# A change to a kernel

A Trainium2 kernel in Tile for eight cores. Each change is traced through the code before it is run; then its result is given, and at the end why.

## The reference

~~~python
import jax, jax.numpy as jnp
from jax import lax
import numpy as np
D_MODEL = 1024
BATCH = 1
SEQ = 256
DEPTH = 2
GRID_W = 64
N_FOURIER_GROUPS = 4
FOURIER_GROUP_DIM = D_MODEL // 8
FOURIER_WIDTH = N_FOURIER_GROUPS * FOURIER_GROUP_DIM
CHUNK = 128
N_GATE_GROUPS = 4
GATE_GROUP_DIM = D_MODEL // 8
GATE_WIDTH = N_GATE_GROUPS * GATE_GROUP_DIM
AB_IN_WIDTH = FOURIER_WIDTH + 2 * GATE_WIDTH
AB_OUT_WIDTH = FOURIER_WIDTH + GATE_WIDTH
HEAD_DIM = 128
N_HEADS = D_MODEL // HEAD_DIM
N_KV_HEADS = 2
KV_GROUP = N_HEADS // N_KV_HEADS
QKV_WIDTH = (N_HEADS + 2 * N_KV_HEADS) * HEAD_DIM
Q_BLOCK = 128
ROPE_THETA = 10000.0
ROPE_FREQS_PER_AXIS = HEAD_DIM // 4
D_FF = ((8 * D_MODEL // 3 + 255) // 256) * 256
EPS = 1e-6
N_EVEN = (DEPTH + 1) // 2
N_ODD = DEPTH // 2
kernel_name = "hybrid_fourier_gmlp_axial_gqa_macaron_encoder"
def rmsnorm(x, g):
    xf = x.astype(jnp.float32)
    y = xf * lax.rsqrt(jnp.mean(xf * xf, axis=-1, keepdims=True) + EPS)
    return (y * g.astype(jnp.float32)).astype(x.dtype)
def swiglu(h, w_gate, w_up, w_down):
    return (jax.nn.silu(h @ w_gate) * (h @ w_up)) @ w_down
def fourier_gating_mixer(h, w_in, v_norm, w_s, b_s, w_out):
    B, S, _ = h.shape
    z = h @ w_in
    f = z[..., :FOURIER_WIDTH].reshape(B, S, N_FOURIER_GROUPS, FOURIER_GROUP_DIM)
    f = jnp.fft.fft2(f.astype(jnp.float32), axes=(1, 3), norm="ortho").real
    f = f.astype(h.dtype).reshape(B, S, FOURIER_WIDTH)
    uv = jax.nn.gelu(z[..., FOURIER_WIDTH:])
    u = uv[..., :GATE_WIDTH]
    v = rmsnorm(uv[..., GATE_WIDTH:].reshape(B, S, N_GATE_GROUPS, GATE_GROUP_DIM), v_norm)
    vc = v.reshape(B, S // CHUNK, CHUNK, N_GATE_GROUPS, GATE_GROUP_DIM)
    s = jnp.einsum('gpq,bcqgd->bcpgd', w_s, vc) + b_s.T[None, None, :, :, None]
    gated = u * s.reshape(B, S, GATE_WIDTH)
    return jnp.concatenate([f, gated], axis=-1) @ w_out
def axial_rope_tables(S):
    rows = S // GRID_W
    row_idx = jnp.broadcast_to(jnp.arange(rows)[:, None], (rows, GRID_W)).reshape(S)
    col_idx = jnp.broadcast_to(jnp.arange(GRID_W)[None, :], (rows, GRID_W)).reshape(S)
    inv_freq = ROPE_THETA ** (-jnp.arange(ROPE_FREQS_PER_AXIS, dtype=jnp.float32) / ROPE_FREQS_PER_AXIS)
    ang = jnp.concatenate([row_idx.astype(jnp.float32)[:, None] * inv_freq[None, :],
                           col_idx.astype(jnp.float32)[:, None] * inv_freq[None, :]], axis=-1)
    return jnp.cos(ang), jnp.sin(ang)
def apply_rope(x, cos, sin):
    B, S, H, D = x.shape
    xp = x.astype(jnp.float32).reshape(B, S, H, D // 2, 2)
    x0, x1 = xp[..., 0], xp[..., 1]
    c = cos[None, :, None, :]
    s = sin[None, :, None, :]
    y = jnp.stack([x0 * c - x1 * s, x0 * s + x1 * c], axis=-1)
    return y.reshape(B, S, H, D).astype(x.dtype)
def axial_gqa(h, w_qkv, q_norm, k_norm, w_o):
    B, S, _ = h.shape
    qkv = h @ w_qkv
    q = qkv[..., :N_HEADS * HEAD_DIM].reshape(B, S, N_HEADS, HEAD_DIM)
    k = qkv[..., N_HEADS * HEAD_DIM:(N_HEADS + N_KV_HEADS) * HEAD_DIM].reshape(B, S, N_KV_HEADS, HEAD_DIM)
    v = qkv[..., (N_HEADS + N_KV_HEADS) * HEAD_DIM:].reshape(B, S, N_KV_HEADS, HEAD_DIM)
    cos, sin = axial_rope_tables(S)
    q = apply_rope(rmsnorm(q, q_norm), cos, sin) * (HEAD_DIM ** -0.5)
    k = apply_rope(rmsnorm(k, k_norm), cos, sin)
    nb = S // Q_BLOCK
    qb = q.reshape(B, nb, Q_BLOCK, N_KV_HEADS, KV_GROUP, HEAD_DIM).transpose(1, 0, 2, 3, 4, 5)
    def block(q_blk):
        sc = jnp.einsum('bqkgd,bskd->bkgqs', q_blk, k, preferred_element_type=jnp.float32)
        p = jax.nn.softmax(sc, axis=-1)
        return jnp.einsum('bkgqs,bskd->bqkgd', p.astype(v.dtype), v)
    o = lax.map(block, qb)
    o = o.transpose(1, 0, 2, 3, 4, 5).reshape(B, S, N_HEADS * HEAD_DIM)
    return o @ w_o
def setup_float32(seed: int = 0) -> dict:
    key = jax.random.key(0)
    ks = jax.random.split(key, 24)
    f32 = jnp.float32
    def w(k, shape, fan_in):
        return jax.random.normal(k, shape, f32) * (fan_in ** -0.5)
    def gain(k, shape):
        return 1.0 + 0.02 * jax.random.normal(k, shape, f32)
    return {
        "x": jax.random.normal(ks[0], (BATCH, SEQ, D_MODEL), f32),
        "ffn1_norm": gain(ks[1], (DEPTH, D_MODEL)),
        "ffn1_w_gate": w(ks[2], (DEPTH, D_MODEL, D_FF), D_MODEL),
        "ffn1_w_up": w(ks[3], (DEPTH, D_MODEL, D_FF), D_MODEL),
        "ffn1_w_down": w(ks[4], (DEPTH, D_FF, D_MODEL), D_FF),
        "mix_norm": gain(ks[5], (DEPTH, D_MODEL)),
        "ab_w_in": w(ks[6], (N_EVEN, D_MODEL, AB_IN_WIDTH), D_MODEL),
        "ab_v_norm": gain(ks[7], (N_EVEN, N_GATE_GROUPS, GATE_GROUP_DIM)),
        "ab_w_s": w(ks[8], (N_EVEN, N_GATE_GROUPS, CHUNK, CHUNK), CHUNK),
        "ab_b_s": gain(ks[9], (N_EVEN, N_GATE_GROUPS, CHUNK)),
        "ab_w_out": w(ks[10], (N_EVEN, AB_OUT_WIDTH, D_MODEL), AB_OUT_WIDTH),
        "attn_w_qkv": w(ks[11], (N_ODD, D_MODEL, QKV_WIDTH), D_MODEL),
        "attn_q_norm": gain(ks[12], (N_ODD, HEAD_DIM)),
        "attn_k_norm": gain(ks[13], (N_ODD, HEAD_DIM)),
        "attn_w_o": w(ks[14], (N_ODD, N_HEADS * HEAD_DIM, D_MODEL), N_HEADS * HEAD_DIM),
        "ffn2_norm": gain(ks[15], (DEPTH, D_MODEL)),
        "ffn2_w_gate": w(ks[16], (DEPTH, D_MODEL, D_FF), D_MODEL),
        "ffn2_w_up": w(ks[17], (DEPTH, D_MODEL, D_FF), D_MODEL),
        "ffn2_w_down": w(ks[18], (DEPTH, D_FF, D_MODEL), D_FF),
        "final_norm": gain(ks[19], (D_MODEL,)),
    }
def reference_float32(x, ffn1_norm, ffn1_w_gate, ffn1_w_up, ffn1_w_down, mix_norm,
              ab_w_in, ab_v_norm, ab_w_s, ab_b_s, ab_w_out,
              attn_w_qkv, attn_q_norm, attn_k_norm, attn_w_o,
              ffn2_norm, ffn2_w_gate, ffn2_w_up, ffn2_w_down, final_norm):
    for layer in range(DEPTH):
        x = x + 0.5 * swiglu(rmsnorm(x, ffn1_norm[layer]), ffn1_w_gate[layer],
                             ffn1_w_up[layer], ffn1_w_down[layer])
        h = rmsnorm(x, mix_norm[layer])
        i = layer // 2
        if layer % 2 == 0:
            x = x + fourier_gating_mixer(h, ab_w_in[i], ab_v_norm[i], ab_w_s[i],
                                         ab_b_s[i], ab_w_out[i])
        else:
            x = x + axial_gqa(h, attn_w_qkv[i], attn_q_norm[i], attn_k_norm[i], attn_w_o[i])
        x = x + 0.5 * swiglu(rmsnorm(x, ffn2_norm[layer]), ffn2_w_gate[layer],
                             ffn2_w_up[layer], ffn2_w_down[layer])
    return rmsnorm(x, final_norm)
_drawn_inputs = setup_float32
def setup_float32(seed=0):
    import zlib
    import numpy as np
    out = dict(_drawn_inputs(seed))
    spreads = {}
    factors = {'ffn1_norm': 4.815,
     'mix_norm': 3.323,
     'ab_v_norm': 7.763,
     'ab_b_s': 7.877,
     'attn_q_norm': 29.54,
     'attn_k_norm': 25.717,
     'ffn2_norm': 6.114,
     'final_norm': 8.028}
    for name, (base, spread) in spreads.items():
        noise = np.random.default_rng([zlib.crc32(name.encode()), seed]).standard_normal(out[name].shape)
        drawn = base * np.exp(spread * noise) if base else spread * noise
        out[name] = __import__('jax').numpy.asarray(drawn.astype(out[name].dtype))
    for name, factor in factors.items():
        out[name] = (out[name] * factor).astype(out[name].dtype)
    return out
def setup_inputs():
    return {k: jnp.asarray(v).astype(jnp.bfloat16) for k, v in setup_float32(0).items()}
def reference(**inputs):
    out = reference_float32(**{k: v.astype(jnp.float32) for k, v in inputs.items()})
    return jax.tree.map(lambda v: v.astype(jnp.bfloat16), out)
~~~

## The kernel

This version passes the check below. Parts that the changes do not touch are left out, as marked.

~~~python
import numpy as np
import ml_dtypes
import concourse.bass as bass
import concourse.tile as tile
from concourse import mybir
ALL = ("core_a", "core_b", "hbm")
BF = mybir.dt.bfloat16
F32 = mybir.dt.float32
I32 = mybir.dt.int32
HF = mybir.dt.float16
ACT = mybir.ActivationFunctionType
ALU = mybir.AluOpType
AX = mybir.AxisListType
ENG = mybir.EngineType
P = 128
D = 1024
KT = 8
HS = 352
NS = 2
T = 256 // NS
TO = T // 8
W = KT * TO
EPS = 1e-6
PS = 1.0 / 64
RS_K, RS_S, RS_A, RS_B, RS_C = 1587601152.0, -4.41, 3.7265551576353593, 5.507511431433243, 4.880844425134606
def input_shard_spec():
    spec = {}
    for f in ("ffn1", "ffn2"):
        spec[f + "_w_gate"] = (None, None, ALL)
        spec[f + "_w_up"] = (None, None, ALL)
        spec[f + "_w_down"] = (None, ALL, None)
    spec["attn_w_o"] = (None, ALL, None)
    return spec
def _tables():
    hf, bf = np.float16, ml_dtypes.bfloat16
# ... lines 36 to 46 left out
    sel = np.tile(np.eye(16), (8, 1))
# ... lines 48 to 52 left out
    identb = np.concatenate([ident, epsr, sel], 1)
    rows, cols = s // 64, s % 64
    inv = 10000.0 ** (-np.arange(32, dtype=np.float32) / 32)
    a = np.concatenate([rows[:, None] * inv[None], cols[:, None] * inv[None]], 1)
    cosr = np.repeat(np.cos(a), 2, 1)
    sinr = np.repeat(np.sin(a), 2, 1) * np.tile([-1.0, 1.0], 64)
    rope = np.concatenate([cosr[:128], cosr[128:], sinr[:128], sinr[128:]], 1)
    return big.astype(hf), percore.astype(hf), rope.astype(hf), identb.astype(bf)
def kernel(tc, ins, outs):
    nc = tc.nc
# ... lines 63 to 66 left out
    ident_d = nc.inline_tensor(ident_np, name="ident_tab")
    pid = nc.sync.partition_id()
    apid = nc.scalar.partition_id()
    agrp = apid // 2
    grp = pid // 2
    kv = pid // 4
    dma = nc.sync.dma_start
    adma = nc.scalar.dma_start
    with (
        tc.sbuf_pool(name="const", bufs=1) as cp,
        tc.sbuf_pool(name="wts", bufs=1) as wp,
        tc.sbuf_pool(name="act", bufs=2) as ap,
        tc.sbuf_pool(name="comm", bufs=1) as mp,
        tc.psum_pool(name="ps", bufs=1) as ps,
    ):
        rs_send = [[mp.tile([P, D], HF, name=f"rss{i}_{s}") for s in range(NS)] for i in range(2)] * 3
        rs_recv = [[mp.tile([P, D], HF, name=f"rsr{i}_{s}") for s in range(NS)] for i in range(6)]
        ag_send = [[mp.tile([P, W], HF, name=f"ags{i}_{s}") for s in range(NS)] for i in range(2)] * 3
        ag_recv = [mp.tile([P, NS, 8, KT, TO], HF, name=f"agr{i}") for i in range(5)]
        nr_send = [[mp.tile([P, TO], F32, name=f"nrs{i}_{s}") for s in range(NS)] for i in range(2)] * 3
        nr_recv = [mp.tile([P, NS, 8, TO], F32, name=f"nrr{i}") for i in range(5)]
        nc_send = [[mp.tile([TO, 1], F32, name=f"ncs{i}_{s}") for s in range(NS)] for i in range(2)]
        nc_recv = [[mp.tile([P, 1], F32, name=f"ncr{i}_{s}") for s in range(NS)] for i in range(2)]
        fin_send = [mp.tile([TO, D], HF, name=f"fs{s}") for s in range(NS)]
        fin_recv = [mp.tile([8 * TO, D], HF, name=f"fr{s}") for s in range(NS)]
        fr_send = [mp.tile([TO, 1], F32, name=f"frs{s}") for s in range(NS)]
        fr_recv = [mp.tile([8 * TO, 1], F32, name=f"frr{s}") for s in range(NS)]
        V = nc.vector
        A = nc.scalar
        warmw = cp.tile([P, 256], BF, name="warmw")
        V.memset(warmw[:], 0.0)
        nhalf = cp.tile([P, 1], F32, name="nhalf")
        nc.gpsimd.memset(nhalf[:], -0.5)
        scr = cp.tile([1, 1], F32, name="scr")
        V.memset(scr[:], 0.0)
        xt = [cp.tile([P, D], BF, name=f"xt{c}") for c in range(2)]
        identb = cp.tile([P, 2 * P + 16], BF, name="identb")
        idb = identb[:, 0:P]
        big = cp.tile([P, 1024], HF, name="big")
        rowg = cp.tile([16, P], BF, name="rowg")
        rowg2 = cp.tile([40, P], BF, name="rowg2")
        xo = cp.tile([NS * TO, D], BF, name="xo")
        dma(out=xt[0][:], in_=ins["x"][0, 0:128, :])
        adma(out=identb[:], in_=ident_d[:, :])
        adma(out=rowg[:], in_=ins["ffn1_norm"].rearrange("l (j p) -> (l j) p", p=P))
        def ffn_tiles(name, l):
            g = wp.tile([P, KT, HS], BF, name=f"{name}g{l}")
            u = wp.tile([P, KT, HS], BF, name=f"{name}u{l}")
            d = wp.tile([P, 3, D], BF, name=f"{name}d{l}")
            V.memset(d[0:32, 2, :], 0.0)
            return g, u, d
        def ffn_pieces(tiles, name, l, hd):
            g, u, d = tiles
            out = []
            for t, n in ((g, "_w_gate"), (u, "_w_up")):
                src = ins[name + n][l].rearrange("(k p) m -> p k m", p=P)
                for k in range(0, KT, 2):
                    out.append((t[:, k:k + 2, :], src[:, k:k + 2, :], 0.55))
            ds_ = ins[name + "_w_down"][l]
            for m in range(2):
                for r in range(0, 128, hd):
                    out.append((d[r:r + hd, m, :], ds_[m * 128 + r:m * 128 + r + hd, :], 0.8 * hd / 128))
            out.append((d[32:128, 2, :], ds_[256:352, :], 0.6))
            return out
        f1l0 = ffn_tiles("ffn1", 0)
        for n, (o, i, _) in enumerate(ffn_pieces(f1l0, "ffn1", 0, 128)):
            if n == 6:
                dma(out=xt[1][:], in_=ins["x"][0, 128:256, :])
            dma(out=o, in_=i)
        dma(out=xo[:], in_=ins["x"][0].rearrange("(s t) d -> s t d", s=NS)[:, bass.ds(pid * TO, TO), :])
        dma(out=rowg2[0:16, :], in_=ins["mix_norm"].rearrange("l (j p) -> (l j) p", p=P))
        dma(out=rowg2[16:32, :], in_=ins["ffn2_norm"].rearrange("l (j p) -> (l j) p", p=P))
        dma(out=rowg2[32:40, :], in_=ins["final_norm"].rearrange("(j p) -> j p", p=P))
        f2l0 = ffn_tiles("ffn2", 0)
        wf = wp.tile([P, KT, 128], BF, name="wf")
        wu = wp.tile([P, KT, 128], BF, name="wu")
        wv = wp.tile([P, KT, 128], BF, name="wv")
        wout = wp.tile([P, D], BF, name="wout")
        wsr = wp.tile([P, P], BF, name="wsr")
        wsT = wp.tile([P, P], HF, name="wsT")
        dmat = wp.tile([P, 128], HF, name="dmat")
        brow = wp.tile([1, P], BF, name="brow")
        vgain = wp.tile([P, P], BF, name="vgain")
# ... lines 150 to 158 left out
        wkqv = wp.tile([P, KT, 384], BF, name="wkqv")
        wo = wp.tile([P, D], BF, name="wo")
        gqk = cp.tile([P, 2, 128], BF, name="gqk")
        gfin = cp.tile([64, 512], BF, name="gfin")
        rope = wp.tile([P, 2, NS, 128], HF, name="rope")
# ... lines 164 to 180 left out
        def small_loads():
            adma(out=wsr[:], in_=ins["ab_w_s"][0, bass.ds(agrp, 1), :, :].rearrange("o p q -> (o p) q"))
            adma(out=dmat[:], in_=percore_d[bass.ds(apid, 1), :, :].rearrange("o p q -> (o p) q"))
            adma(out=brow[:], in_=ins["ab_b_s"][0, bass.ds(agrp, 1), :])
            vg = ins["ab_v_norm"][0].rearrange("g (h d) -> (g h) d", h=2)
            adma(out=vgain[:, 64:128], in_=vg[bass.ds(apid, 1), :].to_broadcast([P, 64]))
        def release(us):
            while queue and us > 0:
                o, i, cost = queue.pop(0)
                first = o[0:1]
                while len(first.shape) > 2:
                    first = first[:, 0]
                if cost > 0.1:
                    nc.gpsimd.memset(first[:, 0:1], 0.0)
                dma(out=o, in_=i)
                us -= cost
        ones_d = cp.tile([P, P], BF, name="ones_d")
        nc.vector.memset(ones_d[:], 1.0 / D)
        ones_b = cp.tile([P, P], BF, name="ones_b")
        nc.vector.memset(ones_b[:], 1.0)
        ones_f = cp.tile([P, P], F32, name="ones_f")
        nc.vector.memset(ones_f[:], 1.0)
        epsm = identb[:, P:2 * P]
        mm = nc.tensor.matmul
        tr = nc.tensor.transpose
        prm = ps.tile([P, 512], F32, name="prm", tag="prm")
        pr_ = [prm[:, s * 144:s * 144 + W] for s in range(NS)]
        pm_ = [prm[:, s * 144 + W:s * 144 + W + TO] for s in range(NS)]
        def table(f):
            A.activation(scr[:], scr[:], f)
        def rsqrt(*jobs):
            ch = []
            for out, m, n, p in jobs:
                y, e, q = (ap.tile([P, n], F32, name=f"nw{z}{n}")[0:p, :] for z in "yeq")
                ch.append((out, m, y, e, q))
            for out, m, y, e, q in ch:
                V.tensor_scalar(y.bitcast(I32), m.bitcast(I32), -0.5, RS_K, ALU.mult, ALU.add)
            for out, m, y, e, q in ch:
                V.scalar_tensor_tensor(e, y, RS_S, m, ALU.mult, ALU.mult)
            for out, m, y, e, q in ch:
                V.tensor_tensor(e, e, y, ALU.mult)
            for out, m, y, e, q in ch:
                V.scalar_tensor_tensor(q, e, RS_A, e, ALU.add, ALU.mult)
            for out, m, y, e, q in ch:
                V.scalar_tensor_tensor(q, q, RS_B, e, ALU.add, ALU.mult)
            for out, m, y, e, q in ch:
                V.scalar_tensor_tensor(out, q, RS_C, y, ALU.add, ALU.mult)
        ident16 = cp.tile([P, P], HF, name="ident16")
        identf = cp.tile([P, P], F32, name="identf")
        gcol = cp.tile([P, 64], F32, name="gcol")
        h0 = cp.tile([P, KT, 256], HF, name="h0")
        rr0 = cp.tile([P, 256], F32, name="rr0")
        x = [cp.tile([P, W], F32, name=f"x{s}") for s in range(NS)]
        xh = cp.tile([P, KT, 32], HF, name="xh")
        V.memset(xh[:], 0.0)
        sel32 = cp.tile([P, 32], HF, name="sel32")
        V.memset(sel32[:], 0.0)
        fsr = cp.tile([64, 512], HF, name="fsr")
        cgs = cp.tile([P, NS, 2, 128], F32, name="cgs")
        sgs = cp.tile([P, NS, 2, 128], F32, name="sgs")
        def gain(idx):
            return gcol[:, idx * 8:(idx + 1) * 8]
        GI = {"ffn1": 0, "mix": 2, "ffn2": 4, "final": 6}
        def v3(t):
            return t.rearrange("p (j t) -> p j t", j=KT)
        nsem = NS * 18 + 13
        shared = [t[:] for l in rs_recv for t in l] + [t[:] for t in ag_recv + [nr_recv[i] for i in (1, 2, 4)] + nc_recv[0] + nc_recv[1] + fin_recv + fr_recv]
        with (
            tc.collective(replica_groups=[list(range(8))], shared_outs=shared, sems=nsem) as cc,
            tc.manual_schedule(engines={ENG.PE, ENG.Activation, ENG.DVE, ENG.Pool}),
        ):
            sems = list(cc.sems)
            def a2a(dst, src):
                sem = sems.pop()
                inc = cc.remote_dma_broadcast_einops(dst, src, remote_sem=sem, rearrange="R (S p) f -> S (R p) f")
                cc.wait_inc(sem, inc, acquire=[dst])
            def gather(dst, src, pat="R p f -> S p R f"):
                sem = sems.pop()
                inc = cc.remote_dma_broadcast_einops(dst, src, remote_sem=sem, repeat=pat)
                cc.wait_inc(sem, inc, acquire=[dst])
            def h_of(i, s, k):
                return h0[:, k, s * T:(s + 1) * T] if i is None else ag_recv[i][:, s, :, k, :]
            def r_of(i, s, n):
                r = rr0[:, s * T:(s + 1) * T] if i is None else nr_recv[i][:, s].rearrange("p r t -> p (r t)")
                return r.unsqueeze(1).to_broadcast([P, n, T])
            def proj(i, s, dst, w):
                vw = dst if i is None else dst.rearrange("p (r t) -> p r t", r=8)
                for k in range(KT):
                    mm(vw, lhsT=w(k), rhs=h_of(i, s, k), start=k == 0, stop=k == KT - 1)
            st = {}
            HALF = ((0, 1), (1, 0), (3, 1), (4, 0), (5, 1))
            HALF_AG = ((1, 0), (4, 0), (0, 1), (3, 1))
            MC = (0, 128, 224)
            REL = {(i, s): (0, 0, 0) for i in range(6) for s in range(NS)}
# ... lines 275 to 283 left out
            def bank(tag, shape, dt=F32):
                return ps.tile([P] + shape, dt, name="b_" + tag, tag=tag)
            def warm(tag, n):
                t = bank(tag, [256])
                for _ in range(n):
                    mm(t[:], lhsT=warmw[:, 0:128], rhs=warmw[:], start=True, stop=True)
            def start_t(c):
                tp = [bank("pd0", [4, 128], BF)[:], prm[:, 0:256].bitcast(BF).rearrange("p (k t) -> p k t", k=4)]
                if c == 0:
                    gp = bank("pd2", [64], BF)
                    tr(gp[:, 0:16], rowg[:], identb[0:16, 0:16])
                    V.tensor_copy(gcol[:, 0:16], gp[:, 0:16])
                for k in range(KT):
                    tr(tp[k // 4][:, k % 4, :], xt[c][:, k * 128:(k + 1) * 128], idb)
                st["tp", c] = tp
            def start_sq(c):
                ssq = ap.tile([P, 1], F32, name="ssq")
                junk = ap.tile([P, D], HF, name="junk", bufs=1)
                A.activation(junk[:], xt[c][:], ACT.Square, accum_out=ssq[:])
                st["ssq", c] = ssq
            def start_h(c):
                cols = slice(c * 128, (c + 1) * 128)
                for b in range(2 - (c == 0)):
                    V.tensor_tensor(h0[:, 4 * b:4 * b + 4, cols], st["tp", c][b],
                                    gain(0)[:, 4 * b:4 * b + 4].unsqueeze(2).to_broadcast([P, 4, 128]), ALU.mult)
                if c == 0:
                    for k in range(4):
                        A.activation(h0[:, 4 + k, cols], st["tp", c][1][:, k, :], ACT.Copy, scale=gcol[:, 4 + k:5 + k])
            def start_n(c):
                ms = ap.tile([P, 1], F32, name="ms0")
                nc.gpsimd.tensor_scalar(ms[:], st["ssq", c][:], 1.0 / D, EPS, ALU.mult, ALU.add)
                rstd = ap.tile([P, 1], F32, name="rstd0")
                nc.gpsimd.tensor_tensor(rstd[:], ms[:], nhalf[:], ALU.pow)
                dg = ap.tile([P, P], F32, name="dg")
                nc.gpsimd.tensor_scalar(dg[:], identf[:], rstd[:], None, ALU.mult)
                st["dg", c] = dg
            def start_r(c, tag):
                rb = bank(tag, [P])
                mm(rb[:], lhsT=ones_f[:], rhs=st["dg", c][:], start=True, stop=True)
                A.copy(rr0[:, c * 128:(c + 1) * 128], rb[:])
            def ffn_first(w, gidx):
# ... lines 325 to 332 left out
                for pp, wt in ((pg, w[0]), (pu, w[1])):
                    for k in range(KT):
                        if k == 4:
                            if wt is w[0]:
                                start_r(0, "pd0")
                            else:
                                start_t(1)
                        for m in range(3):
                            mm(pp[m][:], lhsT=wt[:, k, MC[m]:MC[m] + 128], rhs=h_of(None, 0, k), start=k == 0, stop=k == KT - 1)
                r = rr0[:, 0:T]
                tg, sg, s2 = (ap.tile([P, 3, T], F32, name=n) for n in ("tg", "sg", "s2"))
                a = ap.tile([P, 3, T], HF, name="a")
# ... lines 345 to 370 left out
                def first():
                    reduce_x(0, 0, 0.5)
                    reduce_h(0, 0, gidx)
                down(0, 1, w, first)
                reduce_r(0, 0)
                warm("pd1", 5)
                return lambda: reduce_x(0, 1, 0.5), lambda: reduce_h(0, 1, gidx), lambda: reduce_r(0, 1)
            def gate(s, hi, w, part):
                lo, n = (0, 2) if part == "A" else (2, 1)
                pg = bank("pg" + part, [n, T])
                for m in range(n):
                    c = MC[lo + m]
                    proj(hi, s, pg[:, m, :], lambda k: w[0][:, k, c:c + 128])
                st["pg", s, part] = pg
            def gate_act(s, hi, which="AB", fin="AB"):
                if which[:1] == "A":
                    for n, dt in (("tg", F32), ("sg", F32), ("s2", F32), ("a", HF)):
                        st[n, s] = ap.tile([P, 3, T], dt, name=n)
# ... lines 389 to 399 left out
            def up(s, hi, w, m):
                if m != 1:
                    st["pu", s, m] = bank("puA" if m == 0 else "puB", [2 - m // 2, T])
                pu = st["pu", s, 0][:, m, :] if m < 2 else st["pu", s, 2][:, 0, :]
                c = MC[m]
                proj(hi, s, pu, lambda k: w[1][:, k, c:c + 128])
            def up_act(s, m, n):
                V.scalar_tensor_tensor(st["a", s][:, m:m + n, :], st["pu", s, m][:], PS, st["s2", s][:, m:m + n, :], ALU.mult, ALU.mult)
            def send(i, s, terms, scale=None, mid=None, between=None):
                out = rs_send[i][s]
                half = (i, s) in HALF
                cuts = [(c, 256) for c in range(0, D, 256)] if half else [(0, 384), (384, 384), (768, 256)]
                tags = ("pd0", "pd1", "pd2", "pgA" if i in (1, 4) else "puA")
                pds = [bank(tags[b], [n]) for b, (c, n) in enumerate(cuts)]
                last = len(terms) - 1
                for z in range(last + 1):
                    if z == 1 and between is not None:
                        between()
                    for b, (c, n) in enumerate(cuts):
                        mm(pds[b][:], lhsT=terms[z][0], rhs=terms[z][1][:, c:c + n], start=z == 0, stop=z == last)
                for b, (c, n) in enumerate(cuts):
                    o = out[:, c:c + n]
                    if b % 2:
                        if scale is None:
                            V.tensor_copy(o, pds[b][:])
                        else:
                            V.tensor_scalar(o, pds[b][:], scale, None, ALU.mult)
                    elif scale is None:
                        A.copy(o, pds[b][:])
                    else:
                        A.activation(o, pds[b][:], ACT.Copy, scale=scale)
                    if half and b % 2:
                        c = b // 2 * 512
                        a2a(rs_recv[i][s][:, c:c + 512], out[:, c:c + 512])
                    if b == 1 and mid is not None:
                        mid()
                    if b == 1 and half and s and i:
                        release(REL[i, s][0])
                if i in (1, 4) and s == 1:
                    return
                if not half:
                    a2a(rs_recv[i][s][:], out[:])
                if not (half and s and i):
                    release(REL[i, s][0])
                if (i, s) == (2, 1):
                    attn_consts(0)
            def down(i, s, w, between=None):
                send(i, s, [(st["a", s][:, m, :], w[2][:, m, :]) for m in range(3)], between=between)
            def reduce_x(i, s, scale):
                for j in range(KT):
                    mm(pr_[s][:, j * TO:(j + 1) * TO], lhsT=rs_recv[i][s][:, j * 128:(j + 1) * 128], rhs=sel32[:, 0:16], start=True, stop=True)
                V.scalar_tensor_tensor(x[s][:], pr_[s], scale / PS, x[s][:], ALU.mult, ALU.add)
                sq = ap.tile([P, W], BF, name="sq")
                A.activation(sq[:], x[s][:], ACT.Square)
                st["sq", s] = sq
            def reduce_h(i, s, gidx):
                xg = ag_send[i][s] if i < 5 else ap.tile([P, W], HF, name="xgf")
                n = 2 if (i, s) in HALF_AG else 1
                w = KT // n
                for k in range(0, KT, w):
                    V.tensor_tensor(v3(xg[:])[:, k:k + w], v3(x[s][:])[:, k:k + w], gain(gidx)[:, k:k + w].unsqueeze(2).to_broadcast([P, w, TO]), ALU.mult)
                    if i < 5:
                        gather(ag_recv[i][:, s, :, k:k + w].rearrange("p r k t -> p r (k t)"), xg[:, k * TO:(k + w) * TO])
                if i < 5:
                    release(REL[i, s][1])
# ... lines 465 to 467 left out
            def reduce_r(i, s, tag=None):
                sq = st["sq", s]
                if i in (0, 3):
                    pm = pm_[s][0:TO, 0:1]
                    mm(pm, lhsT=epsm[:, 0:TO], rhs=ones_b[:, 0:1], start=True, stop=False)
                    for j in range(KT):
                        mm(pm, lhsT=sq[:, j * TO:(j + 1) * TO], rhs=ones_d[:, 0:1], start=False, stop=j == KT - 1)
                    r = nc_send[i // 3][s]
                    V.tensor_copy(r[:], pm)
                    gather(nc_recv[i // 3][s][:], r[:], "R p f -> S (R p) f")
                else:
                    pm = pm_[s] if tag is None else bank(tag, [TO])[:]
                    mm(pm, lhsT=epsm, rhs=ones_b[:, 0:TO], start=True, stop=False)
                    for j in range(KT):
                        mm(pm, lhsT=ones_d[:], rhs=sq[:, j * TO:(j + 1) * TO], start=False, stop=j == KT - 1)
                    r = nr_send[i][s]
                    rsqrt((r[:], pm, TO, P))
                    gather(nr_recv[i][:, s], r[:])
                release(REL[i, s][2])
            def nop():
                pass
            def ffn_tail(i, s, hi, w, cbs):
                fx, fh, fr = cbs
                up(s, hi, w, 0)
                fx()
# ... lines 493 to 502 left out
            def ffn(i, hi, w, gidx, prev):
                def red(s):
                    return lambda: reduce_x(i, s, 0.5), lambda: reduce_h(i, s, gidx), lambda: reduce_r(i, s)
                for s in range(NS):
                    gate(s, hi, w, "A")
                    gate(s, hi, w, "B")
                    gate_act(s, hi)
                    ffn_tail(i, s, hi, w, prev if s == 0 else red(0))
                return red(1)
            def both(i, gidx):
# ... lines 513 to 519 left out
                warm("puA", 5)
                def fr():
                    reduce_r(i, 1)
                    if i == 4:
                        V.tensor_scalar(xh[:, :, 0:TO], v3(x[1][:]), 2 * PS, None, ALU.mult)
                return lambda: reduce_x(i, 1, 1.0), lambda: reduce_h(i, 1, gidx), fr
            def rpow(i, s):
                rcs = ap.tile([P, 1], F32, name="rcs")
                st["rcs", s] = rcs
                nc.gpsimd.tensor_tensor(rcs[:], nc_recv[i // 3][s][:], nhalf[:], ALU.pow)
            def token_cols(i, s):
                hc = ap.tile([P, KT, T], HF, name="hc")
                for k in (0, 4):
                    V.tensor_copy(hc[:, k:k + 4, :].rearrange("p k (r t) -> p r k t", r=8), ag_recv[i][:, s, :, k:k + 4, :])
                return hc
            def fourier(i, hi, gidx, prev):
                fx, fh, fr = prev
                zf = cp.tile([P, 256], HF, name="zf")
                u = cp.tile([P, 256], HF, name="ufm")
                G = [cp.tile([P, T], HF, name=f"G{s}") for s in range(2)]
                ysb, vns = [], []
                def proj_z(s):
                    pz = bank("pgB", [T])
                    proj(hi, s, pz[:], lambda k: wf[:, k, :])
                    A.copy(zf[:, s * T:(s + 1) * T], pz[:])
                def proj_v(s):
                    hc = st["hc", s]
                    pv = bank("pgA", [T])
                    for k in range(KT):
                        mm(pv[:], lhsT=hc[:, k, :], rhs=wv[:, k, :], start=k == 0, stop=k == KT - 1)
                    st["pv", s] = pv
                def proj_u(s):
                    pu = bank("pgB", [T])
                    for k in range(KT):
                        mm(pu[:], lhsT=st["hc", s][:, k, :], rhs=wu[:, k, :], start=k == 0, stop=k == KT - 1)
                    st["pu", s] = pu
                def act_v(s):
                    v = ap.tile([P, 128], F32, name="vgel")
                    A.activation(v[:], st["pv", s][:], ACT.Gelu_apprx_tanh, scale=st["rcs", s][:])
                    st["v", s] = v
                def act_q(s):
                    v = st["v", s]
                    ssv = ap.tile([P, 1], F32, name="ssv")
                    jv = ap.tile([P, 128], BF, name="jv")
                    A.activation(jv[:], v[:], ACT.Square, accum_out=ssv[:])
                    st["v", s] = (v, ssv)
                def norm_v(s):
                    v, ssv = st["v", s]
                    vr = ap.tile([P, 1], F32, name="vr")
                    nc.gpsimd.tensor_scalar(vr[:], ssv[:], 1.0 / 128, EPS, ALU.mult, ALU.add)
                    nc.gpsimd.tensor_tensor(vr[:], vr[:], nhalf[:], ALU.pow)
                    st["vr", s] = vr
                def part_n(s):
                    vn = ap.tile([P, 128], HF, name="vn")
                    V.scalar_tensor_tensor(vn[:], st["v", s][0][:], st["vr", s][:], vgain[:], ALU.mult, ALU.mult)
                    vns.append(vn)
                def act_u(s):
                    ut = ap.tile([P, 128], HF, name="ut")
                    A.activation(ut[:], st["pu", s][:], ACT.Gelu_apprx_tanh, scale=st["rcs", s][:])
                    st["ut", s] = ut
                def turn_u(s):
                    p = prm[:, 320:384].bitcast(HF) if s else bank("pd2", [128], HF)[:]
                    tr(p, st["ut", s][:], ident16[:])
                    V.tensor_copy(u[:, s * T:(s + 1) * T], p)
                def part_y(s):
                    py = bank("pd1", [128])
                    mm(py[:], lhsT=zf[:, s * T:(s + 1) * T], rhs=dmat[:], start=True, stop=True)
                    y = ap.tile([P, 128], HF, name="y")
                    V.tensor_scalar(y[:], py[:], st["rcs", s][:], None, ALU.mult)
                    ysb.append(y)
                def part3(s):
                    cols = slice(s * T, (s + 1) * T)
                    psx = bank("puB", [128])
                    mm(psx[:], lhsT=ones_b[0:1, :], rhs=brow[:], start=True, stop=False)
                    mm(psx[:], lhsT=vns[s][:], rhs=wsT[:], start=False, stop=True)
                    V.scalar_tensor_tensor(G[s][64:128, :], psx[64:128, :], PS, u[64:128, cols], ALU.mult, ALU.mult)
                st["hc", 0] = token_cols(hi, 0)
# ... lines 597 to 606 left out
                warm("puA", 2)
                fr()
                act_u(0)
                norm_v(0)
                turn_u(0)
                pf = bank("pd0", [256])
                def part_f(c):
                    mm(pf[0:64, :], lhsT=ysb[c][:, 0:64], rhs=big[:, c * 256:c * 256 + 256], start=c == 0, stop=False)
                    mm(pf[0:64, :], lhsT=ysb[c][:, 64:128], rhs=big[:, 512 + c * 256:768 + c * 256], start=False, stop=c == 1)
                part_f(0)
                st["hc", 1] = token_cols(hi, 1)
# ... lines 618 to 637 left out
                send(i, 1, [(G[1][:], wout[:])])
                return both(i, gidx)
            def attention(i, hi, gidx, prev):
                fx, fh, fr = prev
                kT = cp.tile([P, 256], HF, name="kT")
                qT = cp.tile([P, 256], HF, name="qT")
                vsb, rqs = [], []
                sc = 128 ** -0.5
                def part_v(s):
                    pv = bank("puB", [128])
                    proj(hi, s, pv[:], lambda k: wkqv[:, k, 256:384])
                    vT = ap.tile([P, 128], HF, name="vT")
                    A.copy(vT[:], pv[:])
                    st["vT", s] = vT
                    st["ss", s] = ap.tile([P, 2], F32, name="ss")
                def part_kq(s, z):
                    pp = bank(("pgA", "pgB")[z], [128])
                    for k in range(KT):
                        mm(pp[:], lhsT=st["hc", s][:, k, :], rhs=wkqv[:, k, z * 128:z * 128 + 128], start=k == 0, stop=k == KT - 1)
                    f = ap.tile([P, 128], F32, name=f"kq{z}") if s == 0 else pp
                    if s == 0:
                        A.copy(f[:], pp[:])
                    j = ap.tile([P, 128], BF, name="jkq")
                    A.activation(j[:], f[:], ACT.Square, accum_out=st["ss", s][:, z:z + 1])
                    st["kq", s, z] = f
                def rope_of(s, zs):
                    for z in zs:
                        f = st["kq", s, z]
                        t1 = ap.tile([P, 128], F32, name="t1")
                        t2 = ap.tile([P, 128], F32, name="t2")
                        o = ap.tile([P, 128], (F32, HF)[z], name=f"ro{z}")
                        fv, tv, gv = (t.rearrange("p (f two) -> p f two", two=2) for t in (f[:], t2[:], sgs[:, s, z, :]))
                        V.tensor_tensor(t1[:], f[:], cgs[:, s, z, :], ALU.mult)
                        for b in range(2):
                            V.tensor_tensor(tv[:, :, b], fv[:, :, 1 - b], gv[:, :, b], ALU.mult)
                        V.tensor_tensor(o[:], t1[:], t2[:], ALU.add)
                        st["ro", s, z] = o
                def epsn(s):
                    ee = ap.tile([P, 1], F32, name="ee")
                    nc.gpsimd.tensor_scalar(ee[:], nc_recv[hi // 3][s][:], EPS, None, ALU.mult)
                    rpow(hi, s)
                    st["ee", s] = ee
                def tok_v(s):
                    pv = bank("puA", [128], HF)
                    tr(pv[:], st["vT", s][:], ident16[:])
                    v = ap.tile([P, 128], HF, name="v")
                    A.activation(v[:], pv[:], ACT.Copy, scale=st["rcs", s][:])
                    vsb.append(v)
                def norm(s, z):
                    r = ap.tile([P, 1], F32, name=f"rkq{z}")
                    nc.gpsimd.tensor_scalar(r[:], st["ss", s][:, z:z + 1], 1.0 / 128, st["ee", s][:], ALU.mult, ALU.add)
                    nc.gpsimd.tensor_tensor(r[:], r[:], nhalf[:], ALU.pow)
                    if z == 0:
                        k16 = ap.tile([P, 128], HF, name="k16")
                        A.activation(k16[:], st["ro", s, 0][:], ACT.Copy, scale=r[:])
                        st["ro", s, 0] = k16
                    else:
                        rq = ap.tile([P, 1], F32, name="rq")
                        nc.gpsimd.tensor_scalar(rq[:], r[:], sc, None, ALU.mult)
                        rqs.append(rq)
                def norm2(s):
                    r = ap.tile([P, 2], F32, name="rkq2")
                    nc.gpsimd.tensor_scalar(r[:], st["ss", s][:], 1.0 / 128, st["ee", s][:], ALU.mult, ALU.add)
                    nc.gpsimd.tensor_tensor(r[:], r[:], nhalf[:].to_broadcast([P, 2]), ALU.pow)
                    k16 = ap.tile([P, 128], HF, name="k16")
                    A.activation(k16[:], st["ro", s, 0][:], ACT.Copy, scale=r[:, 0:1])
                    st["ro", s, 0] = k16
                    rq = ap.tile([P, 1], F32, name="rq")
                    nc.gpsimd.tensor_scalar(rq[:], r[:, 1:2], sc, None, ALU.mult)
                    rqs.append(rq)
                def turn(s, z):
                    p = bank(("pd2", "pd1")[z], [128], HF)
                    tr(p[:], st["ro", s, z][:], ident16[:])
                    o = (kT, qT)[z][:, s * T:(s + 1) * T]
                    if (s, z) == (0, 1):
                        A.copy(o, p[:])
                    else:
                        V.tensor_copy(o, p[:])
                st["hc", 0] = token_cols(hi, 0)
# ... lines 717 to 724 left out
                norm2(0)
                fr()
                tok_v(0)
                epsn(1)
# ... lines 729 to 744 left out
                oT = cp.tile([P, 256], HF, name="oT")
                psc, es_, e_, ptss = [], [], [], []
                for c in range(2):
                    p = bank(("pgA", "pgB")[c], [256])
                    mm(p[:], lhsT=qT[:, c * 128:(c + 1) * 128], rhs=kT[:], start=True, stop=True)
                    psc.append(p)
                tok_v(1)
                for c in range(2):
                    rq = rqs[c]
                    mx = ap.tile([P, 1], F32, name="mx")
                    V.tensor_reduce(mx[:], psc[c][:], AX.X, ALU.max)
                    V.scalar_tensor_tensor(mx[:], mx[:], -1.0, rq[:], ALU.mult, ALU.mult)
                    e = ap.tile([P, 256], HF, name="e")
                    es = ap.tile([P, 1], F32, name="es")
                    A.activation(e[:], psc[c][:], ACT.Exp, bias=mx[:], scale=rq[:], accum_out=es[:])
                    e_.append(e)
                    es_.append(es)
                warm("pd0", 7)
                def turn_e(c):
                    pt = bank(("puA", "puB")[c], [256], HF)
                    for z in range(2):
                        tr(pt[:, z * 128:(z + 1) * 128], e_[c][:, z * 128:(z + 1) * 128], ident16[:])
                    pts = ap.tile([P, 256], HF, name="pts")
                    if c == 0:
                        V.tensor_copy(pts[:], pt[:])
                    else:
                        A.copy(pts[:], pt[:])
                    ptss.append(pts)
                def pv_of(c):
                    po = bank(("pgA", "pgB")[c], [128])
                    for z in range(2):
                        mm(po[:], lhsT=vsb[z][:], rhs=ptss[c][:, z * 128:(z + 1) * 128], start=z == 0, stop=z == 1)
                    V.tensor_scalar(oT[:, c * 128:(c + 1) * 128], po[:], PS, None, ALU.mult)
                turn_e(0)
                V.reciprocal(es_[0][:], es_[0][:])
                pv_of(0)
                turn_e(1)
                V.reciprocal(es_[1][:], es_[1][:])
                warm("pd0", 3)
                send(i, 0, [(oT[:, 0:T], wo[:])], scale=es_[0][:])
                pv_of(1)
                warm("puA", 4)
                send(i, 1, [(oT[:, T:2 * T], wo[:])], scale=es_[1][:])
                return both(i, gidx)
            def late_consts():
                V.tensor_copy(ident16[:], idb)
                V.tensor_copy(sel32[:, 0:16], identb[:, 2 * P:])
                gp = prm[:, 288:308].bitcast(BF)
                tr(gp, rowg2[:], identb[0:40, 0:40])
                xp = prm[:, 384:512].bitcast(BF).rearrange("p (k t) -> p k t", k=KT)
                for k in range(KT):
                    tr(xp[:, k, :], xo[:, k * 128:(k + 1) * 128], identb[0:NS * TO, 0:NS * TO])
                V.tensor_copy(gcol[:, 16:56], gp)
                for s in range(NS):
                    V.tensor_copy(v3(x[s][:]), xp[:, :, s * TO:(s + 1) * TO])
            def fourier_consts():
                wsp = bank("puA", [P], BF)
                tr(wsp[:], wsr[:], idb)
                V.tensor_copy(wsT[:], wsp[:])
            def attn_consts(z):
                g = gqk[:, z, :].unsqueeze(1).to_broadcast([P, NS, 128])
                gv = gqk[:, z, :].rearrange("p (f two) -> p f two", two=2)
                nc.gpsimd.tensor_tensor(cgs[:, :, z, :], rope[:, 0], g, ALU.mult)
                for b in range(2):
                    o, i = (t.rearrange("p s (f two) -> p s f two", two=2)[:, :, :, b] for t in (sgs[:, :, z, :], rope[:, 1]))
                    nc.gpsimd.tensor_tensor(o, i, gv[:, :, 1 - b].unsqueeze(1).to_broadcast([P, NS, 64]), ALU.mult)
            table(ACT.Silu)
            warm("puA", 14)
            prev = ffn_first(f1l0, GI["mix"])
            prev = fourier(1, 0, GI["ffn2"], prev)
            prev = ffn(2, 1, f2l0, GI["ffn1"] + 1, prev)
            prev = ffn(3, 2, f1l1, GI["mix"] + 1, prev)
            prev = attention(4, 3, GI["ffn2"] + 1, prev)
            ffn(5, 4, f2l1, GI["final"], prev)
            yo = [cp.tile([P, D], BF, name=f"yo{s}") for s in range(NS)]
            def final_r(s):
                pm = bank(("pd0", "pd1")[s], [1])
                mm(pm[0:TO, :], lhsT=epsm[:, 0:TO], rhs=ones_b[:, 0:1], start=True, stop=False)
                for j in range(KT):
                    mm(pm[0:TO, :], lhsT=st["sq", s][:, j * TO:(j + 1) * TO], rhs=ones_d[:, 0:1], start=False, stop=j == KT - 1)
                m = ap.tile([TO, 1], F32, name="mfin")
                A.activation(m[:], pm[0:TO, :], ACT.Sqrt)
                return lambda: V.reciprocal(fr_send[s][:], m[:])
            def scale_out(s, c, n, eng):
                o, i = yo[s][:, c:c + n], fin_recv[s][:, c:c + n]
                if eng is V:
                    V.tensor_scalar(o, i, fr_recv[s][:], None, ALU.mult)
                else:
                    A.activation(o, i, ACT.Copy, scale=fr_recv[s][:])
                (dma if eng is V else adma)(out=outs[0][0, s * T:(s + 1) * T, c:c + n], in_=o)
            pat = "R p f -> S (R p) f"
            prow = bank("puB", [512])
            for q in range(2):
                mm(prow[32 * q:32 * q + 32, :], lhsT=warmw[:, 0:32], rhs=wo[:, 0:512], start=True, stop=False)
            for j in range(KT):
                q, c = j // 4, j % 4 * 128
                mm(prow[32 * q:32 * q + 32, c:c + 128], lhsT=xh[:, j, :], rhs=ident16[:], start=False, stop=False)
            py = [bank(t, [512], HF) for t in ("pgA", "pgB")]
            for j in range(KT):
                c = j % 4 * 128
                tr(py[j // 4][0:TO, c:c + 128], st["xg", 0][:, j * TO:(j + 1) * TO], ident16[:])
            V.tensor_copy(fin_send[0][:, 0:512], py[0][0:TO, :])
            A.copy(fin_send[0][:, 512:1024], py[1][0:TO, :])
            gather(fin_recv[0][:], fin_send[0][:], pat)
            final_r(0)()
            gather(fr_recv[0][:], fr_send[0][:], pat)
            warm("pd2", 2)
            reduce_x(5, 1, 0.5)
            for q in range(2):
                mm(prow[32 * q:32 * q + 32, :], lhsT=sel32[:], rhs=rs_recv[5][1][:, q * 512:(q + 1) * 512], start=False, stop=True)
            root = final_r(1)
            for c in (0, 256):
                V.scalar_tensor_tensor(fsr[:, c:c + 256], prow[0:64, c:c + 256], 0.5 / PS, gfin[:, c:c + 256], ALU.mult, ALU.mult)
                for q in range(2):
                    gather(fin_recv[1][:, q * 512 + c:q * 512 + c + 256], fsr[32 * q:32 * q + TO, c:c + 256], pat)
            root()
            gather(fr_recv[1][:], fr_send[1][:], pat)
            scale_out(0, 0, 768, V)
            scale_out(0, 768, 256, A)
            scale_out(1, 0, 768, V)
            scale_out(1, 768, 256, A)
~~~

## The check

Each version is built for the chip and then run in the instruction-level simulator with its race detector on. The run must end, and the outputs must be finite and agree with the reference within bounds. A version can fail by a data race, a semaphore race, a deadlock, NaN or inf, wrong values, a read of memory that it has not written, or a refusal by the build. The simulator fills memory that was never written with NaN and refuses most reads of bytes that still belong to an earlier tile. Tile gives a tile its slot at its first write; tiles of one tag take their slots in the order in which the code first writes them, while other ready work may be reordered; a deadlock over slots is found when the kernel is built. The race detector takes semaphore waits and drains, with what follows from them, as order. Queue order serves between TensorE's matmuls and transposes, except in the row-tile case below; on another engine it does not order a compute instruction's write after an earlier compute instruction's read, whatever the distance. It also counts as data races, when nothing orders them, two engines on one PSUM bank and 32-partition quadrant, reads included; two matmuls from different row tiles of one tiling mode into one bank and quadrant; and two Pool instructions in which different Q7 cores both read or both write the same 16 partitions, the cores being counted from each operand's start partition. A wait on an engine's compute instruction covers its earlier compute instructions. Most reads of SBUF or PSUM bytes last written under another tensor's name are refused, padding included.

## Change 1, to the kernel above

~~~diff
--- before.py
+++ after.py
@@ -88,9 +88,9 @@
         nc_send = [[mp.tile([TO, 1], F32, name=f"ncs{i}_{s}") for s in range(NS)] for i in range(2)]
         nc_recv = [[mp.tile([P, 1], F32, name=f"ncr{i}_{s}") for s in range(NS)] for i in range(2)]
         fin_send = [mp.tile([TO, D], HF, name=f"fs{s}") for s in range(NS)]
-        fin_recv = [mp.tile([8 * TO, D], HF, name=f"fr{s}") for s in range(NS)]
-        fr_send = [mp.tile([TO, 1], F32, name=f"frs{s}") for s in range(NS)]
-        fr_recv = [mp.tile([8 * TO, 1], F32, name=f"frr{s}") for s in range(NS)]
+        fin_recv = [mp.tile([8 * TO, D + 2 * s], HF, name=f"fr{s}") for s in range(NS)]
+        fr_send = mp.tile([TO, 1], F32, name="frs")
+        fr_recv = mp.tile([8 * TO, 1], F32, name="frr")
         V = nc.vector
         A = nc.scalar
         warmw = cp.tile([P, 256], BF, name="warmw")
@@ -235,7 +235,7 @@
         V.memset(xh[:], 0.0)
         sel32 = cp.tile([P, 32], HF, name="sel32")
         V.memset(sel32[:], 0.0)
-        fsr = cp.tile([64, 512], HF, name="fsr")
+        fsr = cp.tile([64, 514], HF, name="fsr")
         cgs = cp.tile([P, NS, 2, 128], F32, name="cgs")
         sgs = cp.tile([P, NS, 2, 128], F32, name="sgs")
         def gain(idx):
@@ -243,8 +243,8 @@
         GI = {"ffn1": 0, "mix": 2, "ffn2": 4, "final": 6}
         def v3(t):
             return t.rearrange("p (j t) -> p j t", j=KT)
-        nsem = NS * 18 + 13
-        shared = [t[:] for l in rs_recv for t in l] + [t[:] for t in ag_recv + [nr_recv[i] for i in (1, 2, 4)] + nc_recv[0] + nc_recv[1] + fin_recv + fr_recv]
+        nsem = NS * 18 + 12
+        shared = [t[:] for l in rs_recv for t in l] + [t[:] for t in ag_recv + [nr_recv[i] for i in (1, 2, 4)] + nc_recv[0] + nc_recv[1] + fin_recv + [fr_recv]]
         with (
             tc.collective(replica_groups=[list(range(8))], shared_outs=shared, sems=nsem) as cc,
             tc.manual_schedule(engines={ENG.PE, ENG.Activation, ENG.DVE, ENG.Pool}),
@@ -818,19 +818,22 @@
             ffn(5, 4, f2l1, GI["final"], prev)
             yo = [cp.tile([P, D], BF, name=f"yo{s}") for s in range(NS)]
             def final_r(s):
+                rows = slice(32 * s, 32 * s + TO)
                 pm = bank(("pd0", "pd1")[s], [1])
-                mm(pm[0:TO, :], lhsT=epsm[:, 0:TO], rhs=ones_b[:, 0:1], start=True, stop=False)
+                mm(pm[rows, :], lhsT=epsm[:, 0:TO], rhs=ones_b[:, 0:1], start=True, stop=False)
                 for j in range(KT):
-                    mm(pm[0:TO, :], lhsT=st["sq", s][:, j * TO:(j + 1) * TO], rhs=ones_d[:, 0:1], start=False, stop=j == KT - 1)
-                m = ap.tile([TO, 1], F32, name="mfin")
-                A.activation(m[:], pm[0:TO, :], ACT.Sqrt)
-                return lambda: V.reciprocal(fr_send[s][:], m[:])
+                    mm(pm[rows, :], lhsT=st["sq", s][:, j * TO:(j + 1) * TO], rhs=ones_d[:, 0:1], start=False, stop=j == KT - 1)
+                m = ap.tile([64, 1], F32, name="mfin")
+                A.activation(m[rows, :], pm[rows, :], ACT.Sqrt)
+                o = fsr[rows, 512:514].bitcast(F32) if s else fr_send[:]
+                return lambda: V.reciprocal(o, m[rows, :])
             def scale_out(s, c, n, eng):
                 o, i = yo[s][:, c:c + n], fin_recv[s][:, c:c + n]
+                r = fin_recv[1][:, D:D + 2].bitcast(F32) if s else fr_recv[:]
                 if eng is V:
-                    V.tensor_scalar(o, i, fr_recv[s][:], None, ALU.mult)
+                    V.tensor_scalar(o, i, r, None, ALU.mult)
                 else:
-                    A.activation(o, i, ACT.Copy, scale=fr_recv[s][:])
+                    A.activation(o, i, ACT.Copy, scale=r)
                 (dma if eng is V else adma)(out=outs[0][0, s * T:(s + 1) * T, c:c + n], in_=o)
             pat = "R p f -> S (R p) f"
             prow = bank("puB", [512])
@@ -847,7 +850,7 @@
             A.copy(fin_send[0][:, 512:1024], py[1][0:TO, :])
             gather(fin_recv[0][:], fin_send[0][:], pat)
             final_r(0)()
-            gather(fr_recv[0][:], fr_send[0][:], pat)
+            gather(fr_recv[:], fr_send[:], pat)
             warm("pd2", 2)
             reduce_x(5, 1, 0.5)
             for q in range(2):
@@ -856,9 +859,10 @@
             for c in (0, 256):
                 V.scalar_tensor_tensor(fsr[:, c:c + 256], prow[0:64, c:c + 256], 0.5 / PS, gfin[:, c:c + 256], ALU.mult, ALU.mult)
                 for q in range(2):
-                    gather(fin_recv[1][:, q * 512 + c:q * 512 + c + 256], fsr[32 * q:32 * q + TO, c:c + 256], pat)
-            root()
-            gather(fr_recv[1][:], fr_send[1][:], pat)
+                    n = 258 if q and c else 256
+                    if n > 256:
+                        root()
+                    gather(fin_recv[1][:, q * 512 + c:q * 512 + c + n], fsr[32 * q:32 * q + TO, c:c + n], pat)
             scale_out(0, 0, 768, V)
             scale_out(0, 768, 256, A)
             scale_out(1, 0, 768, V)
~~~

### Trace

1. The diff, hunk by hunk.
 - `fin_recv[s]` becomes `[8 * TO, D + 2 * s]`: fr0 is [128, 1024], fr1 is [128, 1026], both HF. `fr_send` and `fr_recv` become single tiles, [16, 1] and [128, 1] F32.
 - `fsr` grows from [64, 512] to [64, 514] HF.
 - `nsem` goes from NS*18+13 = 49 to 48. `shared` takes `[fr_recv]`.
 - `final_r` uses `rows = slice(32 * s, 32 * s + TO)` on `pm` and on `m`, now [64, 1]. For s = 1 its result goes into `fsr[rows, 512:514].bitcast(F32)`.
 - `scale_out` takes its scalar for s = 1 from `fin_recv[1][:, D:D + 2].bitcast(F32)`.
 - The call for s = 0 becomes `gather(fr_recv[:], fr_send[:], pat)`.
 - In the closing loop one gather widens to 258 columns with `root()` in front, and the gather of `fr_recv[1]` goes away.

2. Shapes. TO = 128 // 8 = 16, so 8 * TO = 128. Row lengths are 1026 * 2 = 2052 bytes for fr1 and 514 * 2 = 1028 for fsr. Are the F32 views aligned? Column 1024 is byte 2048 and column 512 is byte 1024. Both are multiples of 4, and both row lengths divide by 4, giving 513 and 257 words. SBUF tiles are padded to 32 bytes, so the starts are aligned too. Two HF columns become one F32 column, so the views are [128, 1] and [16, 1]. This meets the element-alignment rule of the Trainium skill's "SBUF — State Buffer". Growth is tens of bytes against removed tiles, so no space sum is needed.

3. Semaphores. Every `a2a` and `gather` does one `sems.pop()`. In the closing part the old count was fin_recv[0], fr_recv[0], four for fin_recv[1], and fr_recv[1], which is 7. The new count is 1 + 1 + 4 = 6. One pop less and one semaphore less agree. Each wait still has its own semaphore, and the wait of the removed transfer went with it, inside the same helper. Some earlier pops are in left-out lines (`both`), which the diff does not touch.

4. The loop by hand.
 - c = 0, q = 0: `q and c` is 0, so n = 256. Source fsr[0:16, 0:256], destination columns 0:256.
 - c = 0, q = 1: `1 and 0` is 0, so n = 256. Source fsr[32:48, 0:256], destination 512:768.
 - c = 256, q = 0: n = 256. Source fsr[0:16, 256:512], destination 256:512.
 - c = 256, q = 1: n = 258, and `root()` runs once. Source fsr[32:48, 256:514], destination 768:1026.
 The destinations tile 0:1026 with neither overlap nor gap. The source has 16 partitions and 8 ranks fill 128 rows, as `R p f -> S (R p) f` asks.

5. Does the widened gather read unwritten bytes? Columns 256:512 of partitions 32:48 come from `V.scalar_tensor_tensor(fsr[:, c:c + 256], ...)`, which covers 64 partitions. Columns 512:514 of partitions 32:48 come from `V.reciprocal(o, m[rows, :])`, called just before the gather. Columns 512:514 of the other partitions stay unwritten, but no line reads them. Both writers use the name `fsr`, and Tile orders the DMA after them.

6. Does the reciprocal race with gathers already reading fsr? Those read columns 0:256 or 256:512, while the reciprocal writes 512:514. The bytes are disjoint. The earlier gather for c = 256, q = 0 also uses other partitions.

7. `final_r(1)`. The output is pm[32:48, 0:1] of pd1, so the column tile starts at 32, a legal start. lhsT is epsm[:, 0:16] or 16 columns of sq, with K = 128 from partition 0. All nine matmuls therefore share one row tile. `start=True` on the first clears the bits of quadrant 1 in that bank, the quadrant the next eight add into. Per the Trainium skill's "PSUM — Partial Sum Buffer", the clear covers the quadrants written, so the sum starts fresh. ACT then reads pm[32:48] and writes m[32:48], partitions matching, and the bank's earlier readers are ordered by the slot of tag pd1.

8. `m` is [64, 1] with two slots. s = 0 writes and reads rows 0:16 and s = 1 rows 32:48. DVE reads m[32:48] and writes fsr[32:48], with lanes in step. It has only one tensor input, so the mixed-quadrant hazard of "VectorE: DVE Perf Modes" does not arise. Why the rows moved is clear as well: the root now lies on the partitions that the q = 1 gather sends. For s = 0, rows 0:16 match `fr_send[:]`.

9. Token order. Output row (R p) of fin_recv[1] holds token p of core R. Partition 32 + p of fsr carries the second half of token p's row, and its root comes from sq column j * 16 + p, which lands on pm partition 32 + p. The scale at columns 1024:1026 of row (R p) therefore belongs to the same token. `yo` and the output use only columns 0:1024.

10. Reads in `scale_out(1, ...)`. V reads columns 0:768 and the scalar at 1024:1026. A reads 768:1024 and the same scalar. Each destination is named in its `acquire=[dst]`, the last being 768:1026, which holds the scalar. V now depends on all four waits. The pointer scalar is F32 [128, 1] and starts at partition 0 like the input. Before, it came from a separate tile of the same dtype.

11. Could the fourth transfer's wait deadlock? root needs ACT's Sqrt, issued in `root = final_r(1)` before the loop. V's order is the two products, the reciprocal, then scale_out. ACT's order is Sqrt, then its scale_out. PE needs nothing from the gathers, so no cycle forms.

12. Is a raw F32 pair carried as HF harmful? A plain copy with equal dtypes on both sides moves bytes, so the value survives. The low half of an F32 can, however, have all five HF exponent bits set, about one value in 32, and 128 are carried. No compute instruction reads those bytes as HF: the HF reads stop at column 1024. The output never contains them. Whether the simulator tests copied data for finiteness by dtype is not shown in the check's text or the code. That stays as residual risk and not as a finding.

13. Leftover names. `fr_send[s]` and `fr_recv[s]` no longer occur in printed lines. `fr` inside the layer functions is a different name. `shared` still lists every destination, fr1 at its full 1026 columns.

14. Weighing. No ordering, bounds, partition or count fault was found. The riskiest new access is the F32 scalar at `fin_recv[1][:, D:D + 2]`. It is closed by `root()` ahead of the 258-column gather, and by that gather's `acquire=[dst]`. The forecast is a pass, with the HF-typed transport of F32 bits as the main doubt.

Verdict before the run: it passes the check (chance of passing: 80 in 100).

### Result

The version produced NaN or inf.

~~~text
concourse.bass_interp.WorkerFailure: Worker process crashed during simulation: 2 (exit code 1), 4 (exit code 1)
Worker 2 raised bass_rust.NonfiniteError: fsr_244 has 2 nan elements, 0.04844961240310078%
(The other workers' errors are in this exception's `raised`, and on stderr.)
~~~

## Trying a fix

Step 12 names this fault and leaves it as residual risk. On worker 2, `fsr_244` is the source of the 258-column gather: 2 / 0.0004844961 = 4128 = 16 * 258 elements. Two 16-bit halves of F32 roots decode as HF NaN. The copy must see them as F32.

~~~diff
--- before.py
+++ after.py
@@ -89,5 +89,5 @@
         nc_recv = [[mp.tile([P, 1], F32, name=f"ncr{i}_{s}") for s in range(NS)] for i in range(2)]
         fin_send = [mp.tile([TO, D], HF, name=f"fs{s}") for s in range(NS)]
-        fin_recv = [mp.tile([8 * TO, D + 2 * s], HF, name=f"fr{s}") for s in range(NS)]
+        fin_recv = [mp.tile([8 * TO, (D, D // 2 + 1)[s]], (HF, F32)[s], name=f"fr{s}") for s in range(NS)]
         fr_send = mp.tile([TO, 1], F32, name="frs")
         fr_recv = mp.tile([8 * TO, 1], F32, name="frr")
@@ -236,5 +236,5 @@
         sel32 = cp.tile([P, 32], HF, name="sel32")
         V.memset(sel32[:], 0.0)
-        fsr = cp.tile([64, 514], HF, name="fsr")
+        fsr = cp.tile([64, 257], F32, name="fsr")
         cgs = cp.tile([P, NS, 2, 128], F32, name="cgs")
         sgs = cp.tile([P, NS, 2, 128], F32, name="sgs")
@@ -826,9 +826,10 @@
                 m = ap.tile([64, 1], F32, name="mfin")
                 A.activation(m[rows, :], pm[rows, :], ACT.Sqrt)
-                o = fsr[rows, 512:514].bitcast(F32) if s else fr_send[:]
+                o = fsr[rows, 256:257] if s else fr_send[:]
                 return lambda: V.reciprocal(o, m[rows, :])
             def scale_out(s, c, n, eng):
-                o, i = yo[s][:, c:c + n], fin_recv[s][:, c:c + n]
-                r = fin_recv[1][:, D:D + 2].bitcast(F32) if s else fr_recv[:]
+                o = yo[s][:, c:c + n]
+                i = fin_recv[1][:, c // 2:(c + n) // 2].bitcast(HF) if s else fin_recv[0][:, c:c + n]
+                r = fin_recv[1][:, D // 2:D // 2 + 1] if s else fr_recv[:]
                 if eng is V:
                     V.tensor_scalar(o, i, r, None, ALU.mult)
@@ -858,10 +859,11 @@
             root = final_r(1)
             for c in (0, 256):
-                V.scalar_tensor_tensor(fsr[:, c:c + 256], prow[0:64, c:c + 256], 0.5 / PS, gfin[:, c:c + 256], ALU.mult, ALU.mult)
+                V.scalar_tensor_tensor(fsr[:, c // 2:c // 2 + 128].bitcast(HF), prow[0:64, c:c + 256], 0.5 / PS, gfin[:, c:c + 256], ALU.mult, ALU.mult)
                 for q in range(2):
                     n = 258 if q and c else 256
                     if n > 256:
                         root()
-                    gather(fin_recv[1][:, q * 512 + c:q * 512 + c + n], fsr[32 * q:32 * q + TO, c:c + n], pat)
+                    h = (q * 512 + c) // 2
+                    gather(fin_recv[1][:, h:h + n // 2], fsr[32 * q:32 * q + TO, c // 2:(c + n) // 2], pat)
             scale_out(0, 0, 768, V)
             scale_out(0, 768, 256, A)
~~~

The four gathers now move F32 columns, the last one 128:257 to 384:513, over the same bytes. A finite HF in the upper half cannot set all eight F32 exponent bits, so packed pairs stay finite, and the roots are true F32. Arithmetic still sees HF through bitcasts. Sizes, semaphores and order are unchanged. The main risks are the new views and a later fault that the stop hid. Chance of passing: 88 in 100.

The patched version passed the check.

The run shows that F32 tiles sent through F32 access patterns satisfy the finite test; nothing was run on a chip. The patch moves the same bytes over the same transfers, so it only quiets the check, and it gives up no part of the change.

## Why change 1 failed

The simulator tests a transfer's data for finiteness in the dtype in which the transfer names it; this fits the failed run and the pass. In both runs that dtype was also the tile's own, so the runs do not separate the two. Before the change each root had its own F32 tile and transfer.

Only the checker objects, and a chip would be expected to carry the roots intact: the Trainium skill's "DMA: Bandwidth & Descriptors" makes a cast depend on differing dtypes, and here both sides are HF, so the copy keeps the bits. This was not run.

The trace in hindsight. Step 12 reached the mechanism and then set it aside: "Whether the simulator tests copied data for finiteness by dtype is not shown", "residual risk and not as a finding". Step 14 called it the main doubt, and the verdict still gave 80.

The step settled only whether a compute instruction reads the bytes as HF, and left open whether a transfer counts as a read for the finite test. The check lists NaN or inf among the failures without limiting it to the outputs, so a test on intermediate data was not excluded.

Its own numbers were not carried through. With about one lower half in 32 and 128 roots over eight cores, about four bad halves are expected, and the chance of none is (31/32)^128, near 2 %. If the test exists, failure is therefore nearly certain, so the forecast rested largely on that one question.

Steps 2 and 5 checked alignment and writers of the F32 view correctly, but did not compare the dtype of the write with that of the gather. The patched version makes the two agree.

To carry over. When a change packs F32 values into the tail of an HF tile and sends them with it, check the dtype of the transfer's access pattern as well as that of the writer and final reader. This simulator judges finiteness by the transfer's dtype, and about one F32 lower half in 32 reads as HF NaN or inf.
